# A change to a kernel

A Trainium2 kernel in Tile. Each change is traced through the code before it is run; then its result is given, and at the end why.

## The inputs

From the reference program:

~~~python
D_MODEL = 1024
BATCH = 1
SEQ = 256
DEPTH = 2
GRID_W = 64
CTX_LEN = 256
RET_HEADS = 4
RET_DK = 128
RET_DV = 128
RET_CHUNK = 128
NA_HEADS = 8
NA_DH = 64
NA_WIN_R = 8
NA_WIN_C = 16
NA_QB = NA_WIN_C
NA_KBW = 2 * NA_WIN_C
POOL_SIZES = (2, 4, 8, 16)
POOL_GROUP = D_MODEL // len(POOL_SIZES)
MOE_GROUPS = 4
MOE_PER_GROUP = 8
MOE_EXPERTS = MOE_GROUPS * MOE_PER_GROUP
MOE_HIDDEN = D_MODEL // 2
MOE_TOPK = 2
ROPE_BASE = 10000.0
LN_EPS = 1e-5
N_MOD = 6
DEEPNORM_ALPHA = (2 * DEPTH) ** 0.25
DEEPNORM_BETA = (8 * DEPTH) ** -0.25
RET_QKW = RET_HEADS * RET_DK
RET_VW = RET_HEADS * RET_DV
NA_W = NA_HEADS * NA_DH
MIX_W = RET_VW + NA_W
OFF_RK = 0
OFF_RV = OFF_RK + RET_QKW
OFF_NK = OFF_RV + RET_VW
OFF_NV = OFF_NK + NA_W
KV_COLS = OFF_NV + NA_W
OFF_RQ = KV_COLS
OFF_RG = OFF_RQ + RET_QKW
OFF_NQ = OFF_RG + RET_VW
IN_COLS = OFF_NQ + NA_W
kernel_name = 'hybrid_retention_natten_pool_hmoe_dit'
_drawn_inputs = setup_inputs
def setup_inputs(seed: int = 0) -> dict:
    key = jax.random.key(seed)
    ks = jax.random.split(key, 21)
    f32 = jnp.float32
    def nrm(k, shape, scale):
        return jax.random.normal(k, shape, f32) * scale
    n_ab = (DEPTH + 1) // 2
    n_pool = DEPTH // 2
    base_log_decay = -(5.0 + jnp.arange(RET_HEADS, dtype=f32)) * jnp.log(2.0)
    return {
        'x': nrm(ks[0], (BATCH, SEQ, D_MODEL), 1.0),
        'c': nrm(ks[1], (BATCH, D_MODEL), 1.0),
        'ctx': nrm(ks[2], (BATCH, CTX_LEN, D_MODEL), 1.0),
        'c_ctx': nrm(ks[3], (D_MODEL,), 1.0),
        'w_mod': nrm(ks[4], (DEPTH, D_MODEL, N_MOD * D_MODEL), 0.5 * D_MODEL ** -0.5),
        'b_mod': nrm(ks[5], (DEPTH, N_MOD * D_MODEL), 0.02),
        'ln_g': 1.0 + nrm(ks[6], (DEPTH, 2, D_MODEL), 0.02),
        'ln_b': nrm(ks[7], (DEPTH, 2, D_MODEL), 0.02),
        'ab_w_in': nrm(ks[8], (n_ab, D_MODEL, IN_COLS), D_MODEL ** -0.5),
        'ab_w_out': nrm(ks[9], (n_ab, MIX_W, D_MODEL), DEEPNORM_BETA * MIX_W ** -0.5),
        'ab_log_decay': base_log_decay + nrm(ks[10], (n_ab, 2, RET_HEADS), 0.05),
        'ab_rpb': nrm(ks[11], (n_ab, NA_HEADS, 2 * NA_WIN_R - 1, 2 * NA_WIN_C - 1), 0.1),
        'pool_w': nrm(ks[12], (n_pool, len(POOL_SIZES), POOL_GROUP, POOL_GROUP), DEEPNORM_BETA * POOL_GROUP ** -0.5),
        'pool_scale': 1.0 + nrm(ks[13], (n_pool, D_MODEL), 0.1),
        'moe_w_r1': nrm(ks[14], (DEPTH, D_MODEL, MOE_GROUPS), D_MODEL ** -0.5),
        'moe_b_r1': nrm(ks[15], (DEPTH, MOE_GROUPS), 0.01),
        'moe_w_r2': nrm(ks[16], (DEPTH, MOE_GROUPS, D_MODEL, MOE_PER_GROUP), D_MODEL ** -0.5),
        'moe_b_r2': nrm(ks[17], (DEPTH, MOE_GROUPS, MOE_PER_GROUP), 0.01),
        'moe_w_gate': nrm(ks[18], (DEPTH, MOE_EXPERTS, D_MODEL, MOE_HIDDEN), D_MODEL ** -0.5),
        'moe_w_up': nrm(ks[19], (DEPTH, MOE_EXPERTS, D_MODEL, MOE_HIDDEN), D_MODEL ** -0.5),
        'moe_w_down': nrm(ks[20], (DEPTH, MOE_EXPERTS, MOE_HIDDEN, D_MODEL), DEEPNORM_BETA * MOE_HIDDEN ** -0.5),
    }
def setup_inputs(seed=0):
    import zlib
    import numpy as np
    out = dict(_drawn_inputs(seed))
    spreads = {}
    factors = {'ctx': 2.889,
     'b_mod': 4.933,
     'ab_log_decay': 24.008,
     'ab_rpb': 64.0,
     'pool_scale': 5.708,
     'moe_b_r1': 200.0,
     'moe_b_r2': 47.877}
    for name, (base, spread) in spreads.items():
        noise = np.random.default_rng([zlib.crc32(name.encode()), seed]).standard_normal(out[name].shape)
        drawn = base * np.exp(spread * noise) if base else spread * noise
        out[name] = jnp.asarray(drawn.astype(out[name].dtype))
    for name, factor in factors.items():
        out[name] = (out[name] * factor).astype(out[name].dtype)
    return out
~~~

## The kernel

This version passes the check below. Parts that the changes do not touch are left out, as marked.

~~~python
import math
from contextlib import ExitStack
import numpy as np
import concourse.bass as bass
import concourse.tile as tile
from concourse import mybir
from concourse._compat import with_exitstack
F32 = mybir.dt.float32
I32 = mybir.dt.int32
F32R = mybir.dt.float32r
AF = mybir.ActivationFunctionType
ALU = mybir.AluOpType
AX = mybir.AxisListType
PSUM = bass.MemoryType.PSUM
P = 128
SEQ = 256
D = 1024
NJ = 8
GRID_W = 64
HR = 4
HN = 8
EPS = 1e-5
ALPHA = (2 * 2) ** 0.25
NE = 32
NSTATIC = 3
BIG = 16384.0
ROT = 4
NB = 136
NSLOT = 9
MSB = 2
C_ID, C_COS, C_SIN, C_U, C_IOTA, C_KROW, C_KCOL, C_LT4, C_LT8, C_CAP, C_END = (
    0, 128, 256, 384, 512, 768, 800, 802, 818, 882, 914)
PIECES = [1, 1, 1, 3, 2, 2, 2, 2, 2] + [1] * 23
# ... lines 34 to 48 left out
    key = (31 - e) + np.where(e < NSTATIC, (NSTATIC - e) * BIG, 0)
    k[:, C_KROW:C_KROW + NE] = key[None]
    k[:NE, C_KCOL] = key
    k[:NE, C_KCOL + 1] = e
    k[:, C_LT4:C_LT4 + 16] = (np.arange(4)[None, :] < np.arange(4)[:, None]).reshape(-1)[None]
    k[:, C_LT8:C_LT8 + 64] = (np.arange(8)[None, :] < np.arange(8)[:, None]).reshape(-1)[None]
    k[:, C_CAP:C_CAP + NE] = 32.0 * np.array(PIECES, np.float32)[None]
    band = np.zeros((SEQ, 4, SEQ), np.float32)
    pos = np.arange(SEQ)
    for gi, w in enumerate((2, 4, 8, 16)):
        lo = np.clip(pos - w // 2, 0, SEQ)
        hi = np.clip(pos + (w - w // 2), 0, SEQ)
        kk = np.arange(SEQ)[:, None]
        band[:, gi] = ((kk >= lo[None]) & (kk < hi[None])) / (hi - lo).astype(np.float32)[None]
        band[pos, gi, pos] -= 1.0
    band = band.reshape(2, P, 4, SEQ)
    band = np.stack([band[0, :, :, 0:NB], band[1, :, :, SEQ - NB:]], axis=1)
    band = np.ascontiguousarray(band)
    return k, band
def lay_bias(rpb):
    rpb = np.asarray(rpb)[0]
    out = np.full((2, GRID_W, HN, 6, GRID_W), -1e30, np.float32)
    qc = np.arange(GRID_W)
    ws = np.clip(qc - 8, 0, GRID_W - 16)
    for q in range(GRID_W):
        kc = np.arange(ws[q], ws[q] + 16)
        for r2 in range(2):
            for d in range(6):
                out[r2, q, :, d, kc] = rpb[:, d - 2 - r2 + 7, kc - q + 15].T
    out = out.reshape(P, HN // 2, 12, GRID_W)
    return np.concatenate([out, np.zeros((P, HN // 2, 4, GRID_W), np.float32)], axis=2)
@with_exitstack
def kern(ctx: ExitStack, tc: tile.TileContext, x, c, cx, c_ctx, w_mod, b_mod, ln, w_in, w_out,
         log_decay, bias, pool_w, pool_scale, wr, br, w_gate, w_up, w_down, consts, band, out):
    nc = tc.nc
    V, S, G, T = nc.vector, nc.scalar, nc.gpsimd, nc.tensor
    keep = ctx.enter_context(tc.tile_pool(name="keep", bufs=1))
    mrp = ctx.enter_context(tc.tile_pool(name="mrp", bufs=2))
    bigp = ctx.enter_context(tc.tile_pool(name="big", bufs=NSLOT))
    ring = ctx.enter_context(tc.tile_pool(name="ring", bufs=4))
    dpool = ctx.enter_context(tc.tile_pool(name="dscr", bufs=1, space=bass.MemoryType.DRAM))
    kc = keep.tile([P, C_END], F32, name="kc")
    h = keep.tile([P, 2, D], F32, name="h")
    tp = keep.tile([P, 2, NJ, P], F32, name="tp")
    one1 = keep.tile([P, 1], F32, name="one1")
    ones = one1.to_broadcast([P, P])
    scc = keep.tile([P, 2, NJ], F32, name="scc")
    rows = keep.tile([P, D], F32, name="rows")
    zb = keep.tile([P, 2], mybir.dt.bfloat16, name="zb")
    bm = keep.tile([96, P], F32, name="bm")
    mods = dpool.tile([2, 6 * D], F32, name="mods")
    fus = dpool.tile([4, 2, D], F32, name="fus")
    ident = kc[:, C_ID:C_ID + P]
    umat = kc[:, C_U:C_U + P]
    iota = kc[:, C_IOTA:C_IOTA + 256]
    def big_tile(name, dt=F32):
        return bigp.tile([P, 4096], dt, tag="big", name=name)
    def bc():
        return ring.tile([P, D], F32, tag="bc", name="bc")
    nrow = [0]
    def row_load(src):
        n = src.shape[0]
        r = -(-nrow[0] // n) * n % 4
        nrow[0] = r + n
        G.dma_start(out=rows.rearrange("(g r) n -> g r n", r=32)[r:r + n, 0, :], in_=src)
        return range(r, r + n)
    def row_cast(rs):
        ts = []
        for r in rs:
            t = bc()
            G.partition_broadcast(t, rows[32 * r:32 * r + 1, :], channels=P)
            ts.append(t)
        return ts
    def bvec(src):
        return row_cast(row_load(src))
    def mod_bc(L, m):
        return bvec(mods[L:L + 1, m * D:(m + 1) * D])[0]
    wrt = keep.tile([P, NJ, 36], F32, name="wrt")
    brt = keep.tile([36, 1], F32, name="brt")
    def router_weights(L):
        G.dma_start(out=wrt, in_=wr[L])
        G.dma_start(out=brt, in_=br[L].rearrange("(p n) -> p n", n=1))
    def mod_load(w, L, m, half):
        src = w_mod[L, :, m * D + half * 512:m * D + half * 512 + 512].rearrange("(p j) n -> p j n", j=NJ)
        if len(w) == 1:
            nc.sync.dma_start(out=w[0].rearrange("p (j n) -> p j n", j=NJ), in_=src)
        else:
            for k in range(2):
                nc.sync.dma_start(out=w[k].rearrange("p (j n) -> p j n", j=4), in_=src[:, 4 * k:4 * k + 4])
    def mod_piece(pp, w, L, m, half, col=None, cs=None, summed=False):
        lo = m * D + half * 512
        wj = w if summed else [v[:, 512 * j:512 * j + 512] for v in w for j in range(NJ // len(w))]
        r = 4 * (12 * L + 2 * m + half)
        pm = pp.tile([P, 512], F32, tag="ps", name="pm")
        for g in range(4):
            T.matmul(pm[32 * g:32 * g + 32, 0:P], ident[0:96, r + g:r + g + 1].to_broadcast([96, 32]), bm, start=True, stop=False)
        for j in range(len(wj)):
            cj = ones[:, 0:32] if summed else scc[:, 0, j:j + 1].to_broadcast([P, 32]) if col is None else cs[:, j, :]
            for g in range(4):
                T.matmul(pm[32 * g:32 * g + 32, 0:P], cj, wj[j][:, g * P:g * P + P], start=False, stop=j == len(wj) - 1)
        mr = mrp.tile([P, P], F32, tag="mr", name="mr")
        if m in (1, 4):
            V.tensor_scalar(out=mr, in0=pm[:, 0:P], scalar1=1.0, scalar2=None, op0=ALU.add)
        else:
            V.tensor_copy(mr, pm[:, 0:P])
        if col is not None:
            pt = pp.tile([P, 512], F32, tag="ps", name="pt")
            T.transpose(pt[:, 0:P], mr, ident)
            V.tensor_copy(col[:, :, 4 * half:4 * half + 4], pt[:, 0:P].rearrange("p (g s r) -> p s g r", g=4, s=2)[:, :, :, 0])
        else:
            G.dma_start(out=mods[L, lo:lo + 512].rearrange("(g n) -> g n", g=4), in_=mr.rearrange("(g r) n -> g r n", r=32)[:, 0, :])
    def fuse(f, i, L, which, m):
        f = f[0:8, 0:512].rearrange("p (k n) -> p k n", k=4)
        G.dma_start(out=f[:, 0:2, :], in_=ln[L, which].rearrange("k (a b) -> a k b", a=8))
        G.dma_start(out=f[:, 2:4, :], in_=mods[L if which == 0 else L + 1, m * D:(m + 2) * D].rearrange("(k a b) -> a k b", k=2, a=8))
        G.tensor_mul(f[:, 0, :], f[:, 0, :], f[:, 3, :])
        G.tensor_mul(f[:, 1, :], f[:, 1, :], f[:, 3, :])
        G.tensor_add(f[:, 1, :], f[:, 1, :], f[:, 2, :])
        G.dma_start(out=fus[i].rearrange("k (a b) -> a k b", a=8), in_=f[:, 0:2, :])
    def layer_norm(z, g, b, dst, xn=True, done=None, rest=None):
        def as_z(ap, z):
            return ap.rearrange("p (a n) -> p a n", a=2) if len(z.shape) == 3 else ap
        st = keep.tile([P, 2, 2, 6], F32, tag="lnst", name="lnst")
        mv = keep.tile([P, 2, 2], F32, tag="lnmv", name="lnmv")
        rs = keep.tile([P, 2, 2], F32, tag="lnrs", name="lnrs")
        zz = {}
        def stats(tt):
            zz[tt] = [z(tt, hf) for hf in range(2)]
            for hf in range(2):
                V.bn_stats(out=st[:, tt, hf, :], in_=zz[tt][hf])
        for tt in range(2):
            if tt not in zz:
                stats(tt)
            if rest and not tt:
                stats(1)
            zs = zz[tt]
            V.bn_aggr(out=mv[:, tt, :], in_=st[:, tt, :, :].rearrange("p a b -> p (a b)"))
            r0, r1 = rs[:, tt, 0:1], rs[:, tt, 1:2]
            V.tensor_scalar(out=r0, in0=mv[:, tt, 1:2], scalar1=EPS, scalar2=None, op0=ALU.add)
            V.reciprocal(r0, r0)
            S.activation(r0, r0, AF.Sqrt)
            for hf in range(2):
                sl = slice(hf * 512, hf * 512 + 512)
                o, cut = dst(tt, hf)
                z_ = zs[hf]
# ... lines 194 to 199 left out
            for hf in range(0 if rest else 2):
                sl = slice(hf * 512, hf * 512 + 512)
                o, cut = dst(tt, hf)
                V.scalar_tensor_tensor(out=o, in0=o, scalar=r0, in1=cut(b[:, sl]), op0=ALU.mult, op1=ALU.add)
# ... lines 204 to 210 left out
    def add_h(y, gate=None):
        def z(tt, hf):
            sl = slice(hf * 512, hf * 512 + 512)
            zh, yv = h[:, tt, sl], y[tt, hf]
            if gate is not None:
                V.tensor_mul(yv, yv, gate[:, sl])
            if len(yv.shape) == 3:
                z3 = zh.rearrange("p (a n) -> p a n", a=2)
                V.scalar_tensor_tensor(out=z3, in0=z3, scalar=ALPHA, in1=yv, op0=ALU.mult, op1=ALU.add)
            else:
                V.scalar_tensor_tensor(out=zh, in0=zh, scalar=ALPHA, in1=yv, op0=ALU.mult, op1=ALU.add)
            return zh
        return z
    def finish_h(L, which, rs=None, w=1024):
        g, b = row_cast(row_load(ln[L, which]) if rs is None else rs)
        def step(f, t, tt, sl):
            f(h[:, tt, sl], h[:, tt, sl], t[:, sl])
        return [lambda f=f, t=t, tt=tt, n=n: step(f, t, tt, slice(n, n + w))
                for tt in range(2) for f, t in ((V.tensor_mul, g), (V.tensor_add, b)) for n in range(0, D, w)]
    def perm_dst(tt, hf):
        return tp[:, tt, :, 64 * hf:64 * hf + 64].rearrange("p j a -> p a j"), lambda v: v.rearrange("p (a j) -> p a j", j=NJ)
    def flat(tt, hf):
        return tp[:, tt, 4 * hf:4 * hf + 4, :].rearrange("p j a -> p (j a)"), lambda v: v
    def flat_h(tt, hf):
        return h[:, tt, hf * 512:hf * 512 + 512], lambda v: v
# ... lines 236 to 240 left out
    def slot_at(k):
        if k not in slots:
            slots[k] = big_tile("slot")
        return slots[k]
    def slot():
        nslot[0] += 1
        return slot_at((nslot[0] - 1) % NSLOT)
    def expert_parts(eid, cond=None):
        kw = {} if cond is None else {"cond": cond}
        views = []
        def gu(hf):
            wv = slot().rearrange("p (m j n) -> p m j n", m=2, j=4)
            for m, src in ((0, wgf), (1, wuf)):
                s = src[bass.ds(eid, 1)].rearrange("o (p j) n -> p (o j) n", j=NJ)[:, 4 * hf:4 * hf + 4, :]
                nc.sync.dma_start(out=wv[:, m, :, :], in_=s, **kw)
            views.append(wv)
        def dn():
            wv = slot().rearrange("p (g n) -> p g n", g=4)
            nc.sync.dma_start(out=wv, in_=wdf[bass.ds(eid, 1)].rearrange("o (g p) n -> p (o g) n", p=P), **kw)
            views.append(wv)
        return [lambda: gu(0), lambda: gu(1), dn], views
    pre_parts, pre = [], []
    for e in range(NSTATIC):
        p_, v_ = expert_parts(e)
        pre_parts += p_
        pre.append(v_)
    with ExitStack() as ax:
        at = ax.enter_context(tc.tile_pool(name="att", bufs=1))
        wk = ax.enter_context(tc.tile_pool(name="attw", bufs=2))
        pp = ax.enter_context(tc.tile_pool(name="attps", bufs=8, space=PSUM))
        def ps():
            return pp.tile([P, 512], F32, tag="ps", name="ps")
        hhi, hlo = [big_tile(f"h{i}", F32R).rearrange("p (j n) -> p j n", j=NJ) for i in range(2)]
        whi, wlo = [big_tile(f"w{i}", F32R).rearrange("p (k n) -> p k n", k=2) for i in range(2)]
        sta = [big_tile(f"sta{i}") for i in range(2)]
        unit = [t[:, 2048 * k:2048 * k + 2048] for t in sta for k in range(2)]
        bk, bv_, bq = [big_tile(f"b{i}") for i in range(3)]
        rkT = bk[:, 0:2048].rearrange("p (h n) -> p h n", h=HR)
        nkT = bk[:, 2048:4096].rearrange("p (h n) -> p h n", h=4)
        nv = bv_[:, 0:2048].rearrange("p (t n) -> p t n", t=4)
        rv = bv_[:, 2048:4096].rearrange("p (t n) -> p t n", t=4)
        hx = bv_[:, 2048:4096].rearrange("p (t n) -> p t n", t=2)
        rqT = bq[:, 0:1024].rearrange("p (h n) -> p h n", h=HR)
        nqT = bq[:, 1024:2048].rearrange("p (h n) -> p h n", h=4)
        pTt = [bq[:, 2048 + 1024 * i:3072 + 1024 * i].rearrange("p (k n) -> p k n", k=4) for i in range(2)]
        cs = bq[:, 2048:2304].rearrange("p (j r) -> p j r", j=NJ)
        hraw = [t.rearrange("p (j n) -> p j n", j=NJ) for t in (bv_[:, 0:2048], bk[:, 2048:4096])]
        yT = tp.rearrange("p t j a -> p (t j a)").rearrange("p (j n) -> p j n", j=NJ)
        dd = tp.rearrange("p t j a -> p (t j a)").rearrange("p (k t n) -> p k t n", k=4, t=2)
        cc = at.tile([P, 2, NJ], F32, name="cc")
        nc.sync.dma_start(out=cc[:, 0, :], in_=c[0].rearrange("(p j) -> p j", j=NJ))
        nc.sync.dma_start(out=cc[:, 1, :], in_=c_ctx.rearrange("(p j) -> p j", j=NJ))
        ld = at.tile([P, 8], F32, name="ld")
        S.dma_start(out=ld, in_=log_decay[0].rearrange("a b -> (a b)").unsqueeze(0).partition_broadcast(P))
        S.dma_start(out=bm, in_=b_mod.rearrange("l (a b) -> (l a) b", b=P))
        V.memset(one1, 1.0)
        V.memset(zb, 0.0)
        side = []
        def pump(n):
            for _ in range(n):
                if side:
                    side.pop(0)()
        def split(raw, k):
            for i in range(2):
                sl = slice(1024 * i, 1024 * i + 1024)
                S.copy(whi[:, k, sl], raw[:, sl])
                V.tensor_sub(wlo[:, k, sl], raw[:, sl], whi[:, k, sl].bitcast(F32))
        def three(out_, a, b, start, stop):
            n = len(a)
            ps_ = [(0, 0), (1, 0), (0, 1)]
            for i, (k, l) in enumerate(ps_):
                for j in range(n):
                    T.matmul(out_, a[j][k], b[j][l], start=start and i == 0 and j == 0, stop=stop and i == 2 and j == n - 1)
        def tok(tt):
            def mm(p, k, w):
                three(p, [[v[:, 4 * k + j, tt * P:tt * P + P] for v in (hhi, hlo)] for j in range(4)],
                      [[v[:, j, :] for v in w] for j in range(4)], k == 0, k == 1)
            return mm
        def feat(f, n):
            def mm(p, k, w):
                three(p[:, 0:n], [[v[:, j, f * P:f * P + P] for v in w] for j in range(4)],
                      [[v[:, 4 * k + j, 0:n] for v in (hhi, hlo)] for j in range(4)], k == 0, k == 1)
            return mm
        def turn(src, dst, lo, scale):
            def fin():
                pt = ps()
                for hh in range(HR):
                    T.transpose(pt[:, hh * P:hh * P + P], src[:, hh, :], ident)
                S.mul(dst[:, :, lo:lo + P], pt.rearrange("p (h n) -> p h n", h=HR), scale)
            side.append(fin)
        def rope(p, tt, dst, scale):
            p = p.rearrange("p (h d) -> p h d", h=HR)
            co = kc[:, C_COS + 64 * tt:C_COS + 64 * tt + 64].unsqueeze(1).to_broadcast([P, HR, 64])
            si = kc[:, C_SIN + 64 * tt:C_SIN + 64 * tt + 64].unsqueeze(1).to_broadcast([P, HR, 64])
            rt = bc()
            o = rt[:, 0:512].rearrange("p (h d) -> p h d", h=HR)
            a = rt[:, 512:768].rearrange("p (h d) -> p h d", h=HR)
            b = rt[:, 768:1024].rearrange("p (h d) -> p h d", h=HR)
            V.tensor_mul(o[:, :, 0:64], p[:, :, 0:64], co)
            V.tensor_mul(a, p[:, :, 64:128], si)
            V.tensor_mul(o[:, :, 64:128], p[:, :, 64:128], co)
            V.tensor_mul(b, p[:, :, 0:64], si)
            G.tensor_sub(o[:, :, 0:64], o[:, :, 0:64], a)
            G.tensor_add(o[:, :, 64:128], o[:, :, 64:128], b)
            turn(o, dst, tt * P, scale)
        def rk_out(i, p):
            if i < 2:
                rope(p, i, rkT, 1.0)
            else:
                rt = bc()[:, 0:512]
                S.copy(rt, p)
                turn(rt.rearrange("p (h d) -> p h d", h=HR), rkT, i * P, 1.0)
# ... lines 353 to 363 left out
        def na_scores(f, qt):
            if qt == 0:
                bxs[f] = wk.tile([P, 16, GRID_W], F32, tag="bx", name="bx")
                G.dma_start(out=bxs[f], in_=bias[:, f])
            pr = [ps(), ps()]
            for e in range(2):
                T.matmul(pr[e], nqT[64 * e:64 * e + 64, f, qt * P:qt * P + P], nkT[64 * e:64 * e + 64, f, :], start=True, stop=True)
            for e in range(2):
                s = wk.tile([P, 512], F32, tag="nas", name="nas", bufs=4)
                mx = wk.tile([P, 4], F32, tag="namx", name="namx", bufs=4)
                bf = bxs[f].rearrange("p a b -> p (a b)")
                o = (6 * e + 2 - 2 * qt) * GRID_W
                step = 12 * GRID_W - o
                bv = bf[:, o:o + 256].unsqueeze(1).to_broadcast([P, 2, 256])
                ap_ = [list(a_) for a_ in bv.ap]
                ap_[1][0] = step
# ... lines 380 to 386 left out
        def na_trans(f, qt):
            for e in range(2):
                s = soft.pop((f, qt, e))
                pt = ps()
                for k in range(4):
                    T.transpose(pt[:, k * P:k * P + P], s[:, k * P:k * P + P], ident)
                S.copy(pTt[e][:, :, qt * P:qt * P + P], pt.rearrange("p (k n) -> p k n", k=4))
        def na_out(f):
            po = ps()
            for k in range(4):
                for e in range(2):
                    hd = 2 * f + e
                    T.matmul(po[64 * e:64 * e + 64, 0:256], nv[:, k, hd * 64:hd * 64 + 64], pTt[e][:, k, :], start=k == 0, stop=k == 3)
            V.tensor_copy(yT[:, 4 + f, :], po[:, 0:256])
        def na_tasks():
            q = []
            for f in range(4):
                for qt in range(2):
                    q.append((lambda f=f, qt=qt: na_scores(f, qt), lambda f=f, qt=qt: na_trans(f, qt)))
            side.append(q[0][0])
            for i in range(8):
                if i + 1 < 8:
                    side.append(q[i + 1][0])
                side.append(q[i][1])
                if i % 2:
                    side.append(lambda f=i // 2: na_out(f))
        rpo = []
        dec, sds, yy = [], [], []
        def ret_scores(hh):
            for a in range(2):
                p = ps()
                for b in range(2):
                    jt = 2 * a + b
                    T.matmul(p[:, b * 256:b * 256 + 256], rkT[:, hh, jt * P:jt * P + P], rqT[:, hh, :], start=True, stop=True)
                V.tensor_mul(sds[0][:, hh, 2 * a:2 * a + 2, :], p.rearrange("p (b n) -> p b n", b=2), dec[hh][:, 2 * a:2 * a + 2, :])
        def ret_out(hh):
            if not rpo:
                rpo.extend([ps(), ps()])
            for tt in range(2):
                for jt in range(4):
                    T.matmul(rpo[tt][:, hh * P:hh * P + P], sds[0][:, hh, jt, tt * P:tt * P + P], rv[:, jt, hh * P:hh * P + P],
                             start=jt == 0, stop=jt == 3)
        st = at.tile([P, 2, HR, 6], F32, name="st")
        mv = at.tile([P, 2, HR, 2], F32, name="mv")
        rs = at.tile([P, 2, HR], F32, name="rs")
        def ret_norm(tt):
            for hh in range(HR):
                V.bn_stats(out=st[:, tt, hh, :], in_=rpo[tt][:, hh * P:hh * P + P])
                V.bn_aggr(out=mv[:, tt, hh, :], in_=st[:, tt, hh, :])
            V.tensor_scalar(out=rs[:, tt, :], in0=mv[:, tt, :, 1], scalar1=EPS, scalar2=None, op0=ALU.add)
            V.reciprocal(rs[:, tt, :], rs[:, tt, :])
            S.activation(rs[:, tt, :], rs[:, tt, :], AF.Sqrt)
            for hh in range(HR):
                sl = slice(hh * P, hh * P + P)
                V.scalar_tensor_tensor(out=rg[:, tt, sl], in0=rpo[tt][:, sl], scalar=mv[:, tt, hh, 0:1], in1=rg[:, tt, sl],
                                       op0=ALU.subtract, op1=ALU.mult)
                V.tensor_scalar(out=rg[:, tt, sl], in0=rg[:, tt, sl], scalar1=rs[:, tt, hh:hh + 1], scalar2=None, op0=ALU.mult)
        def ret_trans():
            pts = []
            for tt in range(2):
                pts.append(ps())
                for hh in range(HR):
                    T.transpose(pts[tt][:, hh * P:hh * P + P], rg[:, tt, hh * P:hh * P + P], ident)
            for tt in range(2):
                pt = pts[tt].rearrange("p (h n) -> p h n", h=HR)
                S.copy(yy[0][:, 0, 0:4, tt * P:tt * P + P], pt)
                V.tensor_sub(yy[0][:, 1, 0:4, tt * P:tt * P + P], pt, yy[0][:, 0, 0:4, tt * P:tt * P + P].bitcast(F32))
        shs = at.tile([P, 2, 2, NJ], F32, name="shs")
        WO = (2, 3, 0, 1)
# ... lines 456 to 464 left out
        def fetch():
            while nl[0] < len(items):
                it = items[nl[0]]
                n = 2 if it[0] == "m" else 1
                if n > free[0]:
                    break
                us = [unit[(nu[0] + i) % 4] for i in range(n)]
                if it[0] == "m":
                    mod_load(us, *it[1:])
                elif it[0] == "w":
                    _, b, k = it
                    nc.sync.dma_start(out=us[0].rearrange("p (j n) -> p j n", j=4),
                                      in_=w_in[0, k * 512:k * 512 + 512, b * 512:(b + 1) * 512].rearrange("(j p) n -> p j n", j=4))
                else:
                    r = WO[it[1]] * 256
                    nc.sync.dma_start(out=us[0].rearrange("p (j n) -> p j n", j=2),
                                      in_=w_out[0, r:r + 256, :].rearrange("(j p) n -> p j n", p=P))
                nu[0] += n
                free[0] -= n
                nl[0] += 1
                ready.append((it, us))
                if nl[0] == 8:
                    nc.sync.dma_start(out=kc[:, C_U:], in_=consts[:, C_U:])
                if nl[0] == 3:
                    nc.sync.dma_start(out=hx, in_=cx[0].rearrange("(t p) d -> p t d", p=P))
        def take(kind, use):
            it, us = ready.pop(0)
            assert it[0] == kind
            use(us, *it[1:])
            free[0] += len(us)
            fetch()
        late = []
        def mod_sum(us, L, m, hf):
            t1 = wk.tile([P, 512], F32, tag="ms1", name="ms", bufs=MSB)
            for j in range(8):
                w, cj = us[j // 4][:, 512 * (j % 4):512 * (j % 4) + 512], scc[:, 0, j:j + 1]
                if j == 0:
                    V.tensor_scalar(out=t1, in0=w, scalar1=cj, scalar2=None, op0=ALU.mult)
                else:
                    V.scalar_tensor_tensor(out=t1, in0=w, scalar=cj, in1=t1, op0=ALU.mult, op1=ALU.add)
            rs_ = [t1]
            late.append(lambda: mod_piece(pp, rs_, L, m, hf, summed=True))
        def do_mods():
            while late:
                late.pop(0)()
            while ready and ready[0][0][0] == "m":
                take("m", mod_sum)
        def mod_col():
            take("m", lambda us, L, m, hf: mod_piece(pp, us, L, m, hf, col=shs[:, m], cs=cs))
        def take_w(k):
            take("w", lambda us, *_: split(us[0], k))
        nc.sync.dma_start(out=kc[:, 0:C_U], in_=consts[:, 0:C_U])
        nc.sync.dma_start(out=h, in_=x[0].rearrange("(t p) d -> p t d", p=P))
        fetch()
        router_weights(0)
        S.activation(scc, cc, AF.Silu)
        for s in range(2):
            V.tensor_copy(cs[:, :, 16 * s:16 * s + 16], scc[:, s, :].unsqueeze(2).to_broadcast([P, NJ, 16]))
        ee = at.tile([P, 8], F32, name="ee")
        S.activation(ee, ld, AF.Exp)
        ea = at.tile([P, 8], F32, name="ea")
        V.tensor_scalar(out=ea, in0=ee, scalar1=0.5, scalar2=None, op0=ALU.min)
        z = at.tile([P, 8], F32, name="z")
        V.tensor_scalar(out=z, in0=ea, scalar1=-1.0, scalar2=2.0, op0=ALU.mult, op1=ALU.add)
        V.reciprocal(z, z)
        V.tensor_mul(z, z, ea)
        z2 = at.tile([P, 8], F32, name="z2")
        V.tensor_mul(z2, z, z)
        lg = at.tile([P, 8], F32, name="lg")
        NT = 10
        V.memset(lg, 1.0 / (2 * NT + 1))
        for k in range(NT - 1, -1, -1):
            V.tensor_mul(lg, lg, z2)
            V.tensor_scalar(out=lg, in0=lg, scalar1=1.0 / (2 * k + 1), scalar2=None, op0=ALU.add)
        V.tensor_mul(lg, lg, z)
        V.tensor_scalar(out=lg, in0=lg, scalar1=-2.0, scalar2=None, op0=ALU.mult)
        eb = at.tile([P, 8], F32, name="eb")
        V.tensor_scalar(out=eb, in0=ee, scalar1=0.5, scalar2=None, op0=ALU.max)
        V.tensor_scalar(out=eb, in0=eb, scalar1=-1.0, scalar2=1.0, op0=ALU.mult, op1=ALU.add)
        S.activation(eb, eb, AF.Ln)
        big = at.tile([P, 8], I32, name="big")
        V.tensor_scalar(out=big, in0=ee, scalar1=0.5, scalar2=None, op0=ALU.is_ge)
        V.copy_predicated(lg, big, eb)
        lg256 = at.tile([P, 8], F32, name="lg256")
        V.tensor_scalar(out=lg256, in0=lg, scalar1=256.0, scalar2=None, op0=ALU.mult)
        nlg = at.tile([P, 8], F32, name="nlg")
        V.tensor_scalar(out=nlg, in0=lg, scalar1=-1.0, scalar2=None, op0=ALU.mult)
        di = dd[:, 0].bitcast(I32)
        df, dp, dn = dd[:, 1], dd[:, 2], dd[:, 3]
        G.iota(di, pattern=[[-P, 2], [1, SEQ]], base=0, channel_multiplier=-1)
        V.tensor_copy(df, di)
        V.tensor_scalar(out=dp, in0=df, scalar1=0.0, scalar2=None, op0=ALU.max)
        V.tensor_scalar(out=dn, in0=df, scalar1=0.0, scalar2=-1.0, op0=ALU.min, op1=ALU.mult)
        def decay(hh):
            f, b = slice(hh, hh + 1), slice(4 + hh, 5 + hh)
            dh = ring.tile([P, 4, SEQ], F32, tag="bc", name="dec")
            dec.append(dh)
            ta, tb = [wk.tile([P, 512], F32, tag="nas", name="tdec", bufs=4).rearrange("p (t n) -> p t n", t=2) for _ in range(2)]
            S.activation(dh[:, 0:2, :], dp, AF.Exp, scale=lg[:, f])
            S.activation(ta, dn, AF.Exp, scale=lg[:, b])
            V.tensor_mul(dh[:, 0:2, :], dh[:, 0:2, :], ta)
            for tt in range(2):
                V.tensor_add(dh[:, tt, tt * P:tt * P + P], dh[:, tt, tt * P:tt * P + P], ident)
            S.activation(dh[:, 2:4, :], df, AF.Exp, scale=lg[:, f], bias=lg256[:, f])
            S.activation(tb, df, AF.Exp, scale=nlg[:, b], bias=lg256[:, b])
            V.tensor_add(dh[:, 2:4, :], dh[:, 2:4, :], tb)
        def to_feat(src, dst):
            for j0 in range(0, NJ, 2):
                pt = ps()
                for j in (j0, j0 + 1):
                    for tt in range(2):
                        T.transpose(pt[:, (j - j0) * 256 + tt * P:(j - j0) * 256 + tt * P + P],
                                    src[:, tt, j * P:j * P + P], ident)
                V.tensor_copy(dst[:, j0:j0 + 2, :], pt.rearrange("p (j n) -> p j n", j=2))
        def modulate(s, hf):
            sl = slice(256 * s, 256 * s + 256)
            raw = hraw[s]
            for j in range(4 * hf, 4 * hf + 4):
                if s:
                    S.activation(raw[:, j, :], raw[:, j, :], AF.Identity, scale=shs[:, 1, s, j:j + 1], bias=shs[:, 0, s, j:j + 1])
                else:
                    V.tensor_scalar(out=raw[:, j, :], in0=raw[:, j, :], scalar1=shs[:, 1, s, j:j + 1], scalar2=shs[:, 0, s, j:j + 1],
                                    op0=ALU.mult, op1=ALU.add)
                S.copy(hhi[:, j, sl], raw[:, j, :])
                V.tensor_sub(hlo[:, j, sl], raw[:, j, :], hhi[:, j, sl].bitcast(F32))
        def parts_of(k):
            return [v[:, k, :].rearrange("p (j n) -> p j n", j=4) for v in (whi, wlo)]
# ... lines 592 to 598 left out
        def step(t, some=None):
            n, k = steps[t]
            _, outs, way, *pumps = blocks[n]
            for i in some or range(len(outs)):
                if k == 0:
                    acc[n][i] = ps()
                outs[i](acc[n][i], k, parts_of(t % 2))
                if k:
                    way(i, acc[n][i])
                pump(pumps[k][i])
# ... lines 609 to 653 left out
        fuse(wk.tile([P, 512], F32, tag="nas", name="fz", bufs=4), 0, 0, 0, 3)
# ... lines 655 to 678 left out
    mo = ctx.enter_context(tc.tile_pool(name="mo", bufs=1))
    pa = ctx.enter_context(tc.tile_pool(name="accps", bufs=1, space=PSUM))
    pp = ctx.enter_context(tc.tile_pool(name="mops", bufs=ROT, space=PSUM))
    def ps():
        return pp.tile([P, 512], F32, tag="ps", name="ps")
    gate4 = mo.tile([P, 256], F32, name="gate4")
    def quarters(gate):
        for g in range(4):
            r = slice(32 * g, 32 * g + 32)
            G.tensor_copy(gate4[r, :], gate[r, g * 256:g * 256 + 256])
        return gate4
    zero = zb[:, 0:1].to_broadcast([P, P])
    alphai = mo.tile([P, P], F32, name="alphai")
    G.tensor_scalar(out=alphai, in0=ident, scalar1=ALPHA, scalar2=None, op0=ALU.mult)
    def several(n, shape, name):
        return turns([mo.tile(shape, F32, name=f"{name}{i}") for i in range(n)])
    def turns(ts):
        n = len(ts)
        at_ = [0]
        def nxt():
            at_[0] += 1
            return ts[at_[0] % n]
        return nxt
    se_t = several(1, [P, 2, 4, 32], "se")
    wse_t = several(1, [P, 2, 4, 32], "wse")
    xT4 = mo.tile([P, NJ, 4, 32], F32, name="xT4")
# ... lines 705 to 707 left out
    ct_t = turns([mo.tile([P, 2, P], F32R, name=f"ct{i}") for i in range(2)])
    xT_r = several(1, [P, NJ, 1, 32], "xTr")
    ct_r = turns([mo.tile([P, 2, P], F32R, name="ctr")])
# ... lines 711 to 713 left out
    tick = mo.tile([1, 1], F32, name="tick")
    staged = mo.tile([P, 1024], F32, name="staged")
    stages = [t[:, 512 * i:512 * i + 512] for t in (staged, xT4.rearrange("p j a n -> p (j a n)")) for i in range(2)]
    s_t = turns(stages[0:3])
    y_hi = mo.tile([P, 256], F32R, name="yhi")
    y_lo = mo.tile([P, 256], F32R, name="ylo")
    def acc_tile():
        return pa.tile([P, 2048], F32, tag="acc", name="acc").rearrange("p (g t n) -> p g t n", g=4, t=2)
    def acc_half(acc):
        return lambda tt, hf: acc[:, 2 * hf:2 * hf + 2, tt, :]
    def route(L, mid):
        lgt = mo.tile([P, 2, 36], F32, tag="lgt", name="lgt")
        for tt in range(2):
            tT = []
            for j0 in (0, 4):
                pt = ps()
                for j in range(4):
                    T.transpose(pt[:, j * P:j * P + P], tp[:, tt, j0 + j, :], ident)
                tT.append(s_t())
                S.copy(tT[-1], pt)
# ... lines 734 to 738 left out
            pl = ps()
            T.transpose(pl[:, 0:36], lT, ident[0:36, 0:36])
            V.tensor_copy(lgt[:, tt, :], pl[:, 0:36])
        if mid:
# ... lines 743 to 745 left out
        def t_(shape):
            n = math.prod(shape)
            v = rt[:, used[0]:used[0] + n]
            used[0] += n
            if len(shape) == 1:
                return v
            ax = " ".join("abcd"[:len(shape)])
            return v.rearrange(f"p ({ax}) -> p {ax}", **dict(zip("abcd", shape)))
        def rank(v, n, lo):
            cm, eq, rk = t_([2, n, n]), t_([2, n, n]), t_([2, n])
            li = v.unsqueeze(3).to_broadcast([P, 2, n, n])
            lj = v.unsqueeze(2).to_broadcast([P, 2, n, n])
            V.tensor_tensor(out=eq, in0=lj, in1=li, op=ALU.is_equal)
            V.tensor_mul(eq, eq, kc[:, lo:lo + n * n].rearrange("p (a b) -> p a b", a=n).unsqueeze(1).to_broadcast([P, 2, n, n]))
            V.tensor_tensor(out=cm, in0=lj, in1=li, op=ALU.is_gt)
            V.tensor_add(cm, cm, eq)
            V.tensor_reduce(out=rk, in_=cm, axis=AX.X, op=ALU.add)
            return rk
        lg4 = lgt[:, :, 0:4]
        gh = t_([2, 4])
        V.tensor_scalar(out=gh, in0=rank(lg4, 4, C_LT4), scalar1=0.0, scalar2=None, op0=ALU.is_equal)
        sel, l8 = t_([2, 8]), t_([2, 8, 4])
        V.tensor_tensor(out=l8, in0=lgt[:, :, 4:36].rearrange("p t (g e) -> p t e g", g=4),
                        in1=gh.unsqueeze(2).to_broadcast([P, 2, 8, 4]), op=ALU.mult)
        V.tensor_reduce(out=sel, in_=l8, axis=AX.X, op=ALU.add)
        rk8 = rank(sel, 8, C_LT8)
        o1, o2 = t_([2, 8]), t_([2, 8])
        V.tensor_scalar(out=o2, in0=rk8, scalar1=1.0, scalar2=None, op0=ALU.is_equal)
        V.tensor_scalar(out=o1, in0=rk8, scalar1=0.0, scalar2=None, op0=ALU.is_equal)
        o12 = t_([2, 8])
        V.tensor_add(o12, o1, o2)
        AW = t_([2, 2, 4, 8])
        V.tensor_tensor(out=AW[:, 0], in0=gh.unsqueeze(3).to_broadcast([P, 2, 4, 8]),
                        in1=o12.unsqueeze(2).to_broadcast([P, 2, 4, 8]), op=ALU.mult)
        def a_(k, tt):
            return AW[:, k, tt].rearrange("p a b -> p (a b)")
        pr = ps()
        T.matmul(pr[:, 0:4], umat, a_(0, 0)[:, 0:4], start=True, stop=True)
        T.matmul(pr[:, 4:8], ones, a_(0, 0)[:, 0:4], start=True, stop=False)
        T.matmul(pr[:, 4:8], umat, a_(0, 1)[:, 0:4], start=False, stop=True)
        vs = mo.tile([P, 2, 2, 4], F32, tag="vs", name="vs")
        V.scalar_tensor_tensor(out=vs[:, 0], in0=pr[:, 0:8].rearrange("p (t e) -> p t e", t=2), scalar=1.0, in1=AW[:, 0, :, 0, 0:4],
                               op0=ALU.add, op1=ALU.mult)
        V.tensor_scalar(out=vs[:, 0], in0=vs[:, 0], scalar1=-1.0, scalar2=None, op0=ALU.add)
        def weights():
            mx, ex4, gt_ = t_([2]), t_([2, 4]), t_([2])
            V.tensor_reduce(out=mx, in_=lg4, axis=AX.X, op=ALU.max)
            V.tensor_tensor(out=ex4, in0=lg4, in1=mx.unsqueeze(2).to_broadcast([P, 2, 4]), op=ALU.subtract)
            S.activation(ex4, ex4, AF.Exp)
            v1, v2, tv, e2 = t_([2]), t_([2]), t_([2, 8]), t_([2])
# ... lines 796 to 806 left out
            V.tensor_mul(w2, w1, e2)
            V.tensor_tensor(out=ws, in0=o1, in1=w1.unsqueeze(2).to_broadcast([P, 2, 8]), op=ALU.mult)
            V.tensor_tensor(out=wb, in0=o2, in1=w2.unsqueeze(2).to_broadcast([P, 2, 8]), op=ALU.mult)
            V.tensor_add(ws, ws, wb)
            V.tensor_tensor(out=AW[:, 1], in0=gh.unsqueeze(3).to_broadcast([P, 2, 4, 8]),
                            in1=ws.unsqueeze(2).to_broadcast([P, 2, 4, 8]), op=ALU.mult)
            V.tensor_copy(vs[:, 1], AW[:, 1, :, 0, 0:4])
        def sort():
# ... lines 815 to 819 left out
            prk = ps()
            T.matmul(prk[0:32, 0:128], a_(0, 0), umat, start=True, stop=True)
            T.matmul(prk[0:32, 128:256], a_(0, 0), ones, start=True, stop=False)
            T.matmul(prk[0:32, 128:256], a_(0, 1), umat, start=False, stop=True)
            keyr = mo.tile([32, 32], F32, tag="keyr", name="keyr")
            V.scalar_tensor_tensor(out=keyr, in0=pc[0:32, 0:32], scalar=32.0, in1=kc[0:32, C_KROW:C_KROW + 32], op0=ALU.mult, op1=ALU.add)
            ccol = mo.tile([32, 64], F32, tag="ccol", name="ccol")
            V.tensor_copy(ccol[:, 0:32], pc[0:32, 32:33].to_broadcast([32, 32]))
            V.tensor_scalar(out=ccol[:, 32:64], in0=kc[0:32, C_KCOL + 1:C_KCOL + 2].to_broadcast([32, 32]), scalar1=float(L * NE), scalar2=None, op0=ALU.add)
            keyc = mo.tile([32, 1], F32, tag="keyc", name="keyc")
            V.scalar_tensor_tensor(out=keyc, in0=ccol[:, 0:1], scalar=32.0, in1=kc[0:32, C_KCOL:C_KCOL + 1], op0=ALU.mult, op1=ALU.add)
            gtm = mo.tile([32, 32], F32, tag="gtm", name="gtm")
            V.tensor_scalar(out=gtm, in0=keyr, scalar1=keyc, scalar2=None, op0=ALU.is_gt)
            posc = mo.tile([32, 1], F32, tag="posc", name="posc")
            V.reduce_sum(out=posc, in_=gtm, axis=AX.X)
            pm = mo.tile([32, 32], F32, tag="pm", name="pm")
            V.tensor_scalar(out=pm, in0=iota[0:32, 0:32], scalar1=posc, scalar2=None, op0=ALU.is_equal)
            yield
            pi = ps()
            T.matmul(pi[0:32, 0:32], ccol[:, 0:32], pm, start=True, stop=True)
            T.matmul(pi[0:32, 32:64], ccol[:, 32:64], pm, start=True, stop=True)
            ci = mo.tile([32, 65], I32, tag="ci", name="ci")
            V.tensor_copy(ci[:, 0:64], pi[0:32, 0:64])
            cap = mo.tile([32, 32], F32, tag="gtm", name="gtm")
# ... lines 844 to 848 left out
            for k in range(2):
                for tt in range(2):
                    T.transpose(pat[0:32, (2 * k + tt) * P:(2 * k + tt) * P + P], a_(k, tt), ident)
            awt = stages[0][0:32].rearrange("p (k t n) -> p k t n", k=2, t=2)
            V.tensor_copy(awt, pat[0:32, :].rearrange("p (k t n) -> p k t n", k=2, t=2))
# ... lines 854 to 857 left out
            for tt in range(2):
                T.matmul(pv[:, tt * 32:tt * 32 + 32], vt[:, tt, :], pm, start=True, stop=True)
                T.matmul(pv[:, 64 + tt * 32:64 + tt * 32 + 32], awt[:, 1, tt, :], pm, start=True, stop=True)
            vw = mo.tile([P, 2, 2, 32], F32, tag="vw", name="vw")
            V.tensor_copy(vw, pv[:, 0:128].rearrange("p (k t n) -> p k t n", k=2, t=2))
# ... lines 863 to 879 left out
    def gather1(vw, p, xT):
# ... lines 881 to 891 left out
        for a in range(2):
            T.transpose(pt[:, a * P:a * P + P], xg[:, a * P:a * P + P], ident)
        V.tensor_copy(xT.rearrange("p (q a) n -> p a q n", a=2), pt[:, 0:256].rearrange("p (a q n) -> p a q n", a=2, q=4))
        return end
    def places(vw, p, k, ct_t=ct_t, wt_t=wt_t):
        io = iota[:, 32 * k:32 * k + 32]
        wse = wse_t()
        for tt in range(2):
            V.tensor_scalar(out=wse[:, tt], in0=io.unsqueeze(1).to_broadcast([P, 4, 32]), scalar1=vw[:, 0, tt, p:p + 1],
                            scalar2=vw[:, 1, tt, p:p + 1], op0=ALU.is_equal, op1=ALU.mult)
        pc = ps()
        for tt in range(2):
            T.transpose(pc[:, tt * P:tt * P + P], wse[:, tt].rearrange("p q t -> p (q t)"), ident)
        ct, wt = ct_t(), wt_t()
        V.tensor_scalar(out=ct, in0=pc[:, 0:256].rearrange("p (t n) -> p t n", t=2), scalar1=0.0, scalar2=None, op0=ALU.is_gt)
        V.tensor_reduce(out=wt, in_=pc[:, 0:256], axis=AX.X, op=ALU.add)
        return ct, wt
    def gate_up(ws):
        return lambda j: ws[j // 4][:, :, j % 4, :]
# ... lines 911 to 925 left out
    def flip_h(hg, hT_t=hT_t):
        ph = ps()
        T.transpose(ph[:, 0:P], hg, ident)
        hTt = hT_t()
        anchor[0] = V.tensor_copy(hTt, ph[:, 0:P])
        return hTt
    def down(wq, hTt, wt, gate):
        py = ps()
        for q in range(4):
            w = wq(q)
            for g in range(4):
                T.matmul(py[32 * g:32 * g + 32, 0:256], hTt[:, 32 * q:32 * q + 32], w[:, g * 256:g * 256 + 256], start=q == 0, stop=q == 3)
        y = staged[:, 0:256]
        V.scalar_tensor_tensor(out=y, in0=py[:, 0:256], scalar=wt, in1=gate, op0=ALU.mult, op1=ALU.mult)
        S.copy(y_hi, y)
        V.tensor_sub(y_lo, y, y_hi.bitcast(F32))
    def scatter(ct, acc, last=False):
        for tt in range(2):
            for i, y in enumerate((y_hi, y_lo)):
                for g in range(4):
                    r = slice(32 * g, 32 * g + 32)
                    T.matmul(acc[:, g, tt, :], ct[r, tt, :], y[r, :], start=False, stop=last and tt == 1 and i == 1)
    def over(L, vw, ci, p, k, acc, gate):
        e = G.value_load(ci[0:1, 32 + p:33 + p], min_val=L * NE, max_val=L * NE + NE - 1)
        xT, = gather([(vw, p, k)], xT_r)
        ct, wt = places(vw, p, k, ct_r, wt_r)
        def up(j):
            w = staged.rearrange("p (m n) -> p m n", m=2)
            for m, src in ((0, wgf), (1, wuf)):
                G.dma_start(out=w[:, m:m + 1, :], in_=src[bass.ds(e, 1)].rearrange("o (p j) n -> p (o j) n", j=NJ)[:, j:j + 1, :])
            return w
        def dn(q):
            w = staged
            G.dma_start(out=w.unsqueeze(1), in_=wdf[bass.ds(e, 1)].rearrange("o (g p) n -> p (o g) n", p=P)[:, q:q + 1, :])
            return w
        down(dn, flip_h(hidden(up, xT)), wt, gate)
        scatter(ct, acc)
    ORDER = [0, 1, 2, 12, 13, 3, 14, 26, 15, 4, 16, 27, 17, 5, 18, 28, 19, 6, 20, 29, 21, 22, 23, 7, 30, 24, 8, 31, 25, 11, 10, 9]
    OVER_AT = 20
    def max_chunks(p):
        if p < NSTATIC:
            return 8
        return -(-min(256, 512 // (p - NSTATIC + 1)) // 32)
    def moe(L, pre, gate, hooks, mid=None):
        vs, weights, sort = route(L, mid)
        acc = acc_tile()
        for g in range(4):
            T.matmul(acc[:, g].rearrange("p t n -> p (t n)"), zero, zb[:, 0:1].to_broadcast([P, 512]), start=True, stop=False)
        loaded = {p: pre[p] for p in range(NSTATIC)}
        seq = ORDER
# ... lines 976 to 978 left out
        def count(p):
            return nc.values_load(ci[0:1, p:p + 1], min_val=0, max_val=256)
        def more():
            if nxt[0] == len(seq):
                return None
            p = seq[nxt[0]]
            nxt[0] += 1
            e = nc.sync.value_load(ci[0:1, 32 + p:33 + p], min_val=L * NE, max_val=L * NE + NE - 1)
            n_ = nc.sync.value_load(ci[0:1, p:p + 1], min_val=0, max_val=256)
            parts, loaded[p] = expert_parts(e, cond=n_ > 0)
            for q in parts[:2]:
                q()
            return parts[2]
        def rest(p, n, k):
            with tc.If(n > 32 * k):
                over(L, vw, ci, p, k, acc, gate)
                if k + 1 < max_chunks(p):
                    rest(p, n, k + 1)
# ... lines 997 to 999 left out
        def vals(p):
            return vs if p < NSTATIC else vw
        xs = {}
        def batch(r):
            for r_, x_ in zip(begins[r], gather([(vals(runs[q][1]), *runs[q][1:3]) for q in begins[r]])):
                xs[r_] = x_
# ... lines 1006 to 1013 left out
        for r, (i, p, k, final) in enumerate(runs):
# ... lines 1015 to 1035 left out
            if r + 1 == len(runs):
                scatter(pending, acc, last=True)
            if todo:
                with tc.issue_after(anchor[0].ins):
# ... lines 1040 to 1048 left out
            if i == 10:
                for tt in range(2):
                    for g in range(4):
                        T.matmul(acc[:, g, tt, :], alphai, h[:, tt, g * 256:g * 256 + 256], start=False, stop=False)
            if i == OVER_AT:
                scatter(pending, acc)
                pending = None
                with tc.If(nc.values_load(ci[0:1, 64:65], min_val=0, max_val=256) > 0, preferred_fallthrough_block=False):
                    for p_ in ORDER:
                        if max_chunks(p_) > PIECES[p_]:
# ... lines 1059 to 1074 left out
    def hook0b():
        lnr.append(row_load(fus[2]))
        lnr.append(row_load(ln[0, 1]))
    def mid0():
        for m, hf, k in m1[2:]:
            mod_piece(pp, [slot_at(k)], 1, m, hf)
        for q in pre_parts[5:]:
            q()
# ... lines 1083 to 1100 left out
    for pz in pzs:
        T.matmul(pz, zero, zb[:, 0:1].to_broadcast([P, 512]), start=True, stop=False)
    def windows(src, tt, last):
        for cb in range(8):
            n0 = (cb % 2) * 256 + tt * (SEQ - NB)
            T.matmul(pzs[cb // 2][:, n0:n0 + NB], src[:, cb * P:cb * P + P], bd[:, tt, cb // 2, :], start=False, stop=last and cb % 2 == 1)
    for tt in range(2):
        windows(bf, tt, False)
    end = layer_norm(acc_half(acc), gf, bf, flat, rest=lambda tt, r0: S.mul(bd[:, tt], bd[:, tt], r0))
    for tt in range(2):
        windows(hm[:, tt], tt, tt == 1)
    with tc.issue_after(end.ins):
        V.tensor_mul(pw, pw, gate2.rearrange("p (g n) -> p g n", g=4).unsqueeze(2).to_broadcast([P, 4, 2, 256]))
        for f in finish_h(0, 1, lnr[1]):
            f()
# ... lines 1116 to 1130 left out
    def hook1():
        steps = finish_h(1, 0, w=512)
        lnb.extend(bvec(ln[1, 1]))
        return steps
    gate = quarters(mod_bc(1, 5))
    acc = moe(1, pre, gate, {3: hook1})
    gf, bf = lnb
    layer_norm(acc_half(acc), gf, bf, flat_h, xn=False,
               done=lambda tt: nc.sync.dma_start(out=out[0, tt * P:tt * P + P, :], in_=h[:, tt, :]))
RET_SCALE = 128 ** -0.5
def arrays_of(inputs):
# ... lines 1142 to 1149 left out
    return [('x', a['x']), ('c', a['c']), ('ctx', a['ctx']), ('c_ctx', a['c_ctx']), ('w_mod', a['w_mod']),
            ('b_mod', a['b_mod']), ('ln', np.stack([a['ln_g'], a['ln_b']], axis=2)), ('ab_w_in', a['ab_w_in']),
            ('ab_w_out', a['ab_w_out']), ('ab_log_decay', a['ab_log_decay']), ('ab_rpb', lay_bias(a['ab_rpb'])),
            ('pool_w', a['pool_w']), ('pool_scale', a['pool_scale']),
# ... lines 1154 to 1156 left out
_OUTS = [((1, SEQ, D), 'float32')]
def kernel(**inputs):
    import concourse.bacc as _bacc
    from concourse.bass_utils import run_bass_kernel_spmd as _run
    nc = _bacc.Bacc("TRN2", target_bir_lowering=False, num_devices=1)
    arrays, args = {}, []
    for name, a in arrays_of(inputs):
        arrays[f"in_{name}_dram"] = a
        args.append(nc.dram_tensor(f"in_{name}_dram", a.shape, mybir.dt.from_np(a.dtype), kind="ExternalInput").ap())
    for i, (shape, dtype) in enumerate(_OUTS):
        args.append(nc.dram_tensor(f"out_{i}_dram", shape, mybir.dt.from_np(np.dtype(dtype)), kind="ExternalOutput").ap())
# ... lines 1168 to 1172 left out
~~~

## The check

Each version is built for the chip and then run in the instruction-level simulator with its race detector on. The run must end, and the outputs must be finite and agree with the reference within bounds. A version can fail by a data race, a semaphore race, a deadlock, NaN or inf, wrong values, a read of memory that it has not written, or a refusal by the build. The simulator fills memory that was never written with NaN and refuses most reads of bytes that still belong to an earlier tile. Tile gives a tile its slot at its first write; tiles of one tag take their slots in the order in which the code first writes them, while other ready work may be reordered; a deadlock over slots is found when the kernel is built.

## Change 1, to the kernel above

~~~diff
--- before.py
+++ after.py
@@ -95,7 +95,8 @@
     scc = keep.tile([P, 2, NJ], F32, name="scc")
     rows = keep.tile([P, D], F32, name="rows")
     zb = keep.tile([P, 2], mybir.dt.bfloat16, name="zb")
-    bm = keep.tile([96, P], F32, name="bm")
+    bm = keep.tile([96, 3, P], mybir.dt.bfloat16, name="bm")
+    one3 = keep.tile([96, 32], mybir.dt.bfloat16, name="one3")
     mods = dpool.tile([2, 6 * D], F32, name="mods")
     fus = dpool.tile([4, 2, D], F32, name="fus")
     ident = kc[:, C_ID:C_ID + P]
@@ -141,7 +142,7 @@
         r = 4 * (12 * L + 2 * m + half)
         pm = pp.tile([P, 512], F32, tag="ps", name="pm")
         for g in range(4):
-            T.matmul(pm[32 * g:32 * g + 32, 0:P], ident[0:96, r + g:r + g + 1].to_broadcast([96, 32]), bm, start=True, stop=False)
+            T.matmul(pm[32 * g:32 * g + 32, 0:P], one3[:, (r + g) % 32:(r + g) % 32 + 1].to_broadcast([96, 32]), bm[:, (r + g) // 32, :], start=True, stop=False)
         for j in range(len(wj)):
             cj = ones[:, 0:32] if summed else scc[:, 0, j:j + 1].to_broadcast([P, 32]) if col is None else cs[:, j, :]
             for g in range(4):
@@ -292,9 +293,20 @@
         nc.sync.dma_start(out=cc[:, 1, :], in_=c_ctx.rearrange("(p j) -> p j", j=NJ))
         ld = at.tile([P, 8], F32, name="ld")
         S.dma_start(out=ld, in_=log_decay[0].rearrange("a b -> (a b)").unsqueeze(0).partition_broadcast(P))
-        S.dma_start(out=bm, in_=b_mod.rearrange("l (a b) -> (l a) b", b=P))
+        bmf = bq[0:96, 2304:2688].rearrange("p (k n) -> p k n", k=3)
+        for i in range(3):
+            S.dma_start(out=bmf[32 * i:32 * i + 32], in_=b_mod.rearrange("l (a b) -> (l a) b", b=P).rearrange("(k i) n -> i k n", i=32))
         V.memset(one1, 1.0)
         V.memset(zb, 0.0)
+        V.tensor_copy(bm, bmf)
+        for i in (1, 2, 2):
+            q = slice(32 * i, 32 * i + 32)
+            V.tensor_sub(bmf[q], bmf[q], bm[q])
+            V.tensor_copy(bm[q], bmf[q])
+        for i in range(1, 3):
+            q = slice(32 * i, 32 * i + 32)
+            V.tensor_copy(one3[q], ident[q, q])
+        V.tensor_copy(one3[0:32], ident[0:32, 0:32])
         side = []
         def pump(n):
             for _ in range(n):
~~~

### Trace

1. Hunks in order.
 - Hunk 1: `bm` in pool `keep` goes from [96,128] F32 (512 B per partition) to [96,3,128] bf16 (768 B). A new `one3` [96,32] bf16 (64 B) is added.
 - Hunk 2: the bias matmul in `mod_piece` takes its stationary operand from `one3` instead of `ident`, and its moving operand from `bm[:, (r + g) // 32, :]`. Output is still bank `pm`, partitions 32g..32g+31.
 - Hunk 3: the single DMA into `bm` becomes three DMAs into `bmf`, a view of `bq` columns 2304:2688 on partitions 0:96. VectorE then splits it into `bm` parts and copies `ident` blocks into `one3`.

2. Space. Growth is 320 B per partition in `keep`. The total cannot be formed from the printed lines, and the growth is small, so no sum is made.

3. Do the DMA shapes agree? `b_mod` is [2, 6144]; `"l (a b) -> (l a) b"` with b=128 gives 96 rows. `"(k i) n -> i k n"` with i=32 gives [32,3,128]. The destination `bmf[32 * i:32 * i + 32]` is [32,3,128]: 384 columns, 2304 to 2688. So `bmf[32i+j, k, n]` is bias row 32k+j for i = 0, 1, 2. The partition step lies in dim 0 and the later dims stay within the row. Closed.

4. Does `bmf` collide inside `bq`? `cs` is columns 2048:2304, ending where `bmf` begins. `pTt[0]` is 2048:3072 and overlaps, but its writes come in `na_trans`, traced later than the split; Tile orders them as overlapping accesses of one tile. `rqT` and `nqT` end at 2048. As for slots, the big tiles named here are h0, h1, w0, w1, sta0, sta1, b0, b1, b2: nine, with `NSLOT = 9`. The first write of `bq` now comes earlier, but it needs no release of another tile. No problem there.

5. Is the three-way split right? Let b be the bias.
 - `V.tensor_copy(bm, bmf)`: all three groups hold hi = bf16(b).
 - Trip i=1, q=32:64: `bmf` = b − hi, `bm` = mid.
 - Trip i=2, q=64:96: `bmf` = b − hi, `bm` = mid.
 - Second trip i=2: `bmf` = b − hi − mid, `bm` = lo.
 
 Groups 0, 1, 2 therefore hold hi, mid, lo. Three 8-bit significands cover about 24 bits, so the sum is fp32-like. Each op depends on the previous one through the same tiles, and Tile supplies those waits. Both SBUF inputs of each `tensor_sub` start in the same quadrant: 32 with 32, 64 with 64. The hang between different-quadrant inputs does not arise.

6. Does the selection pick the right row? `r = 4 * (12 * L + 2 * m + half)`.
 - First: L=0, m=0, half=0, g=0 gives row 0: column 0, block 0.
 - Middle: L=0, m=4, half=1 gives r=36; g=1 gives 37: column 5, block 1, bias row 32+5.
 - Last: L=1, m=5, half=1 gives r=92; g=3 gives 95: column 31, block 2, row 64+31.
 
 With `one3[32i+j, c] = (j == c)`, the contraction over 96 partitions adds hi+mid+lo of that row. All indices are in range. Both operands are bf16, start at partition 0, and have 96 partitions. The output is fp32 in PSUM, 128 columns.

7. Accumulation. `start=True` now sits on a bf16 matmul in quadrant g, and the fp32 matmuls with `start=False` follow into the same quadrant and columns. The g loop writes a different quadrant each trip. The Trainium skill's PSUM page puts the clearing at bank × written quadrants, so one g does not clear another's bits. The values add in fp32. Fine, provided `one3` is right.

8. Who writes the bytes that `one3` is copied from, before the copy? The reads are `V.tensor_copy(one3[q], ident[q, q])` for q=32:64 and q=64:96, then `V.tensor_copy(one3[0:32], ident[0:32, 0:32])`. `ident` is `kc[:, C_ID:C_ID + P]`, columns 0:128 of `kc`. Printed writers of `kc`:
 - `nc.sync.dma_start(out=kc[:, 0:C_U], in_=consts[:, 0:C_U])`, which stands after the definitions of `take_w` and `mod_col`, just before the load of `h` and the first `fetch()`.
 - `nc.sync.dma_start(out=kc[:, C_U:], ...)` inside `fetch`, at `nl[0] == 8`, columns from 384 up.
 
 The new copies stand right after the memsets, before `side = []`. Every printed line between there and the `kc` load is a definition or a small tile allocation; the load executes later in Python's order.

9. Could an earlier writer of `kc` exist? Between `kc = keep.tile(...)` and the copies, the printed statements that emit instructions are the loads of `cc`, `ld` and `bmf`, two memsets and the split. `expert_parts(e)` only builds lambdas. The omitted lines 194-199 and 204-210 are inside `layer_norm`, which is not called yet. Lines 236-240 precede `slot_at` and are unseen, but a load of the constants there would make the printed load of `kc[:, 0:C_U]` redundant. On the printed lines nothing writes columns 0:128 first.

10. Could Tile order the copy behind the later DMA? Tile tracks dependencies in traced order through each tile's access history. A read traced before a write becomes write-after-read: the DMA must wait for the read, not the read for the DMA. So the copies into `one3` read the bytes before the constants arrive, on every schedule. Moreover, `kc` has no slot yet, because a tile gets one at its first write. The old code did not have this: likely `ident` was first read in `mod_piece`, reached through `take` after the load was traced.

11. Consequence. Whichever form the catch takes, the first reader of `kc` is the `one3` copy, over unwritten bytes. If it were let through, the simulator's fill puts NaN in `one3`, and every bias matmul would then give NaN in `pm` and onward. That is downstream of the read itself.

12. Remaining places. `bm` is written only at the split and read later by `mod_piece`, so moving it off the ACT DMA loses no wait. The three DMAs write disjoint partitions.

13. Weighing. The split arithmetic, indices, bank use and aliasing hold. The one fault is certain on every schedule: `ident` is read three times before `kc[:, 0:C_U]` is loaded. The forecast is a failure by reading memory not yet written; NaN would be its later effect, and a build refusal over the unplaced tile its less likely label.

Verdict before the run: it reads memory that it has not written, or goes out of bounds (chance of passing: 3 in 100).

### Result

The version read memory that it had not written, or went out of bounds.

~~~text
RuntimeError: Attempt to read data for sbuf tensor kc_69 (id: 6) accessed memory that's uninitialized
~~~

## Trying a fix

Steps 8 to 10 found this. The message's `kc_69` is tile `kc`, whose columns 0:128 the `one3` copies read through `ident` before `kc[:, 0:C_U]` is loaded. The repair traces these copies after that load and before any `mod_piece`.

~~~diff
--- before.py
+++ after.py
@@ -304,8 +304,4 @@
             V.tensor_sub(bmf[q], bmf[q], bm[q])
             V.tensor_copy(bm[q], bmf[q])
-        for i in range(1, 3):
-            q = slice(32 * i, 32 * i + 32)
-            V.tensor_copy(one3[q], ident[q, q])
-        V.tensor_copy(one3[0:32], ident[0:32, 0:32])
         side = []
         def pump(n):
@@ -527,4 +523,8 @@
             take("w", lambda us, *_: split(us[0], k))
         nc.sync.dma_start(out=kc[:, 0:C_U], in_=consts[:, 0:C_U])
+        for i in range(1, 3):
+            q = slice(32 * i, 32 * i + 32)
+            V.tensor_copy(one3[q], ident[q, q])
+        V.tensor_copy(one3[0:32], ident[0:32, 0:32])
         nc.sync.dma_start(out=h, in_=x[0].rearrange("(t p) d -> p t d", p=P))
         fetch()
~~~

The copies now follow the write of columns 0:384 in traced order, so each waits for the constants, and `one3` is full before the first `take` reaches `mod_piece`. No tile or byte is added. The remaining risks are a second fault hidden by this one, in the bf16 bias matmuls that open an fp32 group or in the early first write of `bq`. The trace found both sound, so a pass is likely. Chance of passing: 90 in 100.

The patched version passed the check.

The patched version passed, which bears out the cause in the simulator; it was not run on a chip. The patch cures the fault: the `one3` copies now follow the load they read, and every part of the change stays. It adds only that needed order. One correction: "columns 0:128" is too wide, since `ident[q, q]` and `ident[0:32, 0:32]` read columns 0 to 95 of `kc`.

## Why change 1 failed

The deciding rule is that a read depends only on writes traced before it. It comes from Tile's dependency tracking, and the line order comes from the code. Before the change no printed line read `ident` ahead of its load. A chip would be harmed too (not run): `one3` would take whatever SBUF held, it is never rewritten in the printed code, and every bias matmul in `mod_piece` uses it as its selector.

The trace in hindsight. The forecast was right. Step 8 decided it by placing the load after the copies, and step 10 gave the direction of the dependency; both hold. The 320 B of growth, the nine big tiles and rows 0, 37 and 95 all recount correctly. Step 5's "Each op depends on the previous one" is too broad: trip i=1 works on partitions 32 to 63 and the two trips i=2 on 64 to 95, so the first op of trip i=2 needs the load and the whole-tile `V.tensor_copy(bm, bmf)`, not the results of trip i=1. The split is right all the same. Step 9 rested on left-out lines before `slot_at`; the message settles that they do not fill what was read. Step 10's "`ident` was first read in `mod_piece`" also rests on left-out lines, since the order of the calls is not printed. The result also settles the doubt in step 13 between a build refusal and a read in the simulator. The patched version keeps the split, indices and matmul of steps 3 to 7, which supports them in the simulator only.

To carry over. When a change adds a read of a tile or moves one earlier, find the write that fills the bytes it reads and check that it is traced before the read, because Tile makes a later-traced write wait for the read instead of feeding it.
